# A change to a kernel

A Trainium2 kernel in raw Bass. Each change is traced through the code before it is run; then its result is given, and at the end why.

## The inputs

From the reference program:

~~~python
D_MODEL = 1024
BATCH = 1
SEQ = 512
DEPTH = 1
HEAD_DIM = 64
D_MIX = D_MODEL
A_HEADS = D_MIX // 2 // HEAD_DIM
A_KV = A_HEADS // 4
B_HEADS = D_MIX // 2 // HEAD_DIM
B_KV = B_HEADS // 4
D_A = A_HEADS * HEAD_DIM
D_B = B_HEADS * HEAD_DIM
KV_A = A_KV * HEAD_DIM
KV_B = B_KV * HEAD_DIM
N_HEADS_TOTAL = A_HEADS + B_HEADS
SWA_WINDOW = 128
ATTN_BLOCK = 128
CMP_LEN = 32
CMP_STRIDE = 16
CMP_HIDDEN = 256
SEL_LEN = 64
SEL_TOPK = 16
NSA_WINDOW = 512
NSA_Q_CHUNK = 32
N_NSA_BRANCHES = 3
N_BUCKETS = 32
MAX_DISTANCE = 128
FORCE_BONUS = 1e4
EPS = 1e-6
PROJ_SIZES = (D_A, KV_A, KV_A, D_A,
              D_B, KV_B, KV_B, KV_B, KV_B, KV_B, KV_B, D_B, B_HEADS * N_NSA_BRANCHES)
D_PROJ = sum(PROJ_SIZES)
DEPTH_2 = 2
GRID_W = 64
CTX_LEN = 256
N_MIXERS = 4
NORM_EPS = 1e-6
ROPE_THETA = 10000.0
BLOCK = 128
NEG_INF = -1e30
DIFF_HEADS = D_MODEL // (2 * HEAD_DIM)
DIFF_V_DIM = 2 * HEAD_DIM
DIFF_QK_WIDTH = 2 * DIFF_HEADS * HEAD_DIM
DIFF_V_WIDTH = DIFF_HEADS * DIFF_V_DIM
def setup_inputs(seed=0):
    out = dict(first_inputs(seed))
    for name, value in second_inputs(seed + 1).items():
        if name != "x":
            out[name + "_2"] = value
    return out
def setup_inputs(seed=0):
    import zlib
    import numpy as np
    out = dict(_drawn_inputs(seed))
    spreads = {}
    factors = {'b_ada': 8.0,
     'norm_gain': 5.069,
     'b_nsa_gate': 8.0,
     'q_gain_a': 8.0,
     'k_gain_a': 8.0,
     'sinks': 30.008,
     'q_gain_b': 8.0,
     'k_gain_cmp': 8.0,
     'k_gain_sel': 8.0,
     'k_gain_win': 8.0,
     'cmp_pos_k': 8.0,
     'w_cmp_k1': 4.762,
     'w_cmp_k2': 4.931,
     'rel_bias': 3.548,
     'diff_q_norm_2': 8.0,
     'diff_k_norm_2': 8.0,
     'diff_lam_q1_2': 64.0,
     'diff_lam_k1_2': 64.0,
     'diff_lam_q2_2': 8.0,
     'diff_lam_k2_2': 8.0,
     'diff_subln_2': 30.443,
     'norm2_2': 8.0}
    for name, (base, spread) in spreads.items():
        noise = np.random.default_rng([zlib.crc32(name.encode()), seed]).standard_normal(out[name].shape)
        drawn = base * np.exp(spread * noise) if base else spread * noise
        out[name] = jnp.asarray(drawn.astype(out[name].dtype))
    for name, factor in factors.items():
        out[name] = (out[name] * factor).astype(out[name].dtype)
    return out
~~~

## The kernel

This version passes the check below. Parts that the changes do not touch are left out, as marked.

~~~python
from contextlib import ExitStack
import numpy as np
import concourse.bass as bass
from concourse import mybir
F32 = mybir.dt.float32
F32R = mybir.dt.float32r
ALU = mybir.AluOpType
ACT = mybir.ActivationFunctionType
AX = mybir.AxisListType
P = 128
D = 1024
S = 512
CTX = 256
KEYS = S + CTX
KT = D // P
QT = S // P
HD = 64
FF = 2816
FT = FF // P
NC = (S - 32) // 16 + 1
NCP = 32
# ... lines 22 to 31 left out
V_ADAB, V_POSK, V_POSV = 128, 224, 240
C_ID, C_BLK, C_ONE, C_ROT, C_MASK, C_HOT, C_HEAD, C_COS, C_SIN = 0, 128, 256, 384, 512, 768, 1408, 1424, 1680
C_KEEP = 768
C_ALL = 1936
STAGES = [
    ("x_in", 1, 0, 8, 0, 0),
    ("mods1", 1, 0, 0, 4, 0),
    ("norm_a", 1, 0, 0, 1, 0),
    ("ada_a", 1, 0, 0, 1, 0),
    ("kcvc", 1, 2, 2, 0, 0),
    ("z", 1, 8, 8, 0, 0),
# ... lines 43 to 49 stand in the diff
    ("wo1", 1, 4, 0, 0, 0),
    ("wo2", 1, 4, 0, 0, 0),
    ("ada5", 1, 0, 0, 2, 0),
    ("norm_d", 1, 0, 0, 1, 0),
# ... lines 54 to 68 left out
def starts():
# ... lines 70 to 74 left out
    out["end"] = (g, t, u, n, 0, 0, 0, 0)
    return out
START = starts()
P_Z, P_DIFF, P_UP = START["z"][0], START["diff"][0], START["up0"][0]
# ... lines 79 to 116 left out
TILES = [(g, k, a) for g in range(GROUPS) for k, a in (NEXT_TILES if g else FIRST_TILES)]
# ... lines 118 to 125 left out
def used_by(p):
    b, at = divmod(p - P_DIFF, 2)
# ... lines 128 to 133 left out
def roped_before(n):
    return sum(TILES[m][1] != "V" and TILES[m][2] != 2 for m in range(n))
# ... lines 136 to 148 left out
def splits_at(t):
# ... lines 150 to 152 left out
    for b in range(2, 3 * GROUPS):
        first = min(n for n in range(len(TILES)) if block_of(n) == b - 1) if b > 2 else 2
        out += [2 * b + i for i in range(2) if first + i == t]
    return out
def heads_at(t):
    return {30: [0, 1], 31: [2, 3], 34: [4], 35: [5], 38: [6], STEPS - 1: [7]}.get(t, [])
ATT = [(j, qt, g, 0) for j in range(4) for qt in range(QT) for g in range(2)]
N_A = len(ATT)
ATT += [(4 + j, qt, g, x) for j in range(4) for qt in range(QT) for x in (1, 2) for g in range(2)]
# ... lines 162 to 172 stand in the diff
OUT_STEPS = (0, 1, 3, 4)
def fill_norm(i):
    return sum(FILLS[n][0] != "V" for n in range(i))
def keys_normed(pp):
    return max(2, FILLS.index(("Q", pp - 4)) - 2)
# ... lines 178 to 182 left out
A_SLOTS = 3
def sums_before(n):
    return sum(16 if p[3] else 8 for p in PARTS[:n])
def sums_done(i):
    n, k = divmod(i, KT)
    return sums_before(n) + (2 * k + 2 if PARTS[n][3] else k + 1)
class At:
    def __init__(self, stage, i=0):
        self.g0, self.t0, self.u0, self.n0, self.pg, self.pt, self.pu, self.pn = START[stage]
        self.i, self.stage = i, stage
    def first(self):
        return self.stage in AFTER_NORM and self.i == 0
    def panel(self, j):
        return self.g0 + j + self.pg * self.i
    def tile_round(self, t):
        return (self.t0 + t) // 2 + (self.pt // 2) * self.i
    def small(self, u):
        return self.u0 + u + self.pu * self.i
    def norm(self, n):
        return self.n0 + n + self.pn * self.i
def wait(eng, sem, value):
    if isinstance(value, int) and value <= 0:
        return
    eng.wait_ge(sem, value)
def hybrid_then_diff_conv(nc, ins, consts, dist_rows, dist_table, out):
    with ExitStack() as ctx:
        def sb(name, shape, dt=F32, stack=ctx):
            return stack.enter_context(nc.sbuf_tensor(name, shape, dt))
        def sem(name):
            return ctx.enter_context(nc.semaphore(name))
# ... lines 213 to 218 left out
        CN = sb("CN", [P, C_KEEP])
        VT = sb("VT", [P, 256])
        AW = sb("AW", [P, A_SLOTS, 1024])
        AA = sb("AA", [P, 2, 1024])
        SQ = sb("SQ", [P, 2, S])
        RAW = sb("RAW", [P, 2, S])
        LT = sb("LT", [P, S])
        RS = sb("RS", [P, 2, S])
        SS = sb("SS", [P, S])
        GN = sb("GN", [P, 8])
        CS = sb("CS", [P, 24])
        M1 = sb("M1", [P, 24])
        M2 = sb("M2", [P, 12 * 8])
        MC = sb("MC", [P, 2 * 8])
# ... lines 233 to 238 left out
        GD = sb("GD", [P, 2, HD])
        DS = sb("DS", [P, 116])
        IDENT, BLK, ONES, ROT = (CN[:, c:c + P] for c in (C_ID, C_BLK, C_ONE, C_ROT))
# ... lines 242 to 252 left out
        AC = sb("AC", [P, 1024], F32, one)
# ... lines 254 to 328 left out
        PS = ctx.enter_context(nc.psum_tensor("PS", [P, 8, S], F32))
        SMALL = 7
        SIDE = 1
# ... lines 332 to 340 left out
        tile_done = sem("tile_done")
        acc_free = [sem(f"acc_free{b}") for b in range(2)]
        small_done, small_free = sem("small_done"), sem("small_free")
        sq_ready, raw_ready, rs_ready, nrm_out = sem("sq_ready"), sem("raw_ready"), sem("rs_ready"), sem("nrm_out")
# ... lines 345 to 351 stand in the diff
            "hid_act", "hid_turned", "hid_in", "cmp_k", "cmp_v", "cmp_raw", "cmp_ln", "cmp_sum", "vc_in"))
        dist_out = sem("dist_out")
        h_sq, ss_zero, ss_add = sem("h_sq"), sem("ss_zero"), sem("ss_add")
        ln_rs, ln_scale, ln_t, ln_hi, ln_lo = (sem(n) for n in ("ln_rs", "ln_scale", "ln_t", "ln_hi", "ln_lo"))
# ... lines 356 to 410 left out
        def tile_ready(eng, n):
            if last_of_block(n):
                eng.wait_ge(w_used, used_by(P_DIFF + 2 * block_of(n) + 1))
            else:
                eng.wait_ge(t_done, sum(not last_of_block(m) for m in range(n + 1)))
# ... lines 416 to 420 left out
        def tile_turned(eng, n):
            eng.wait_ge(x_done, TURNS.index(("T", n)) + 1)
        DS_MAX, DS_DEN, DS_DEN1, DS_REC, DS_COEF, DS_OSS, DS_OREC, DS_OT = 0, 8, 16, 18, 20, 24, 32, 40
        DS_OV, DS_ORS, DS_OSC, DS_SS, DS_RS, DS_LN, DS_OLN = 48, 56, 64, 72, 88, 104, 112
        def small(c, n=1):
            return DS[:, c:c + n]
# ... lines 427 to 444 left out
        def wait_accs(eng, stage):
            a = At(stage)
            for t in range(2):
                eng.wait_ge(acc_free[(a.t0 + t) % 2], a.tile_round(t))
# ... lines 449 to 472 left out
        def rows_in(eng, share):
            for v, src in small_rows()[share::2]:
# ... lines 475 to 479 left out
                eng.dma_start(dst, src).then_inc(vec_in, 16)
        @block.sync
        def _(sp):
# ... lines 483 to 491 left out
            def panel(a, j, src, kts=8, cols=P):
                s = a.panel(j) % 2
                wait(sp, w_lo, 2 * (a.panel(j) - 1))
                sp.dma_start(WS[:, s, 0:kts, 0:cols], src).then_inc(w_loaded[s], 16)
# ... lines 496 to 503 left out
            def hidden_in(q):
                w = ins[("w_cmp_k1", "w_cmp_v1")[q // 4]][0][4 * P * (q % 4):4 * P * (q % 4 + 1), :]
                wait(sp, m_lo, q)
                sp.dma_start(MW[:, :, :], w.rearrange("(k p) n -> p k n", p=P)).then_inc(m_loaded, 16)
            def head_pair(a, j, c):
                p = a.panel(j)
                wait(sp, w_lo, 2 * (p - 1))
# ... lines 511 to 538 left out
            for half in range(2):
                for c in range(4):
                    p = At("att").panel(8 + c) if half == 0 else At("w_out2").panel(c)
                    wait(sp, w_lo, 2 * (p - 1))
# ... lines 543 to 547 left out
            def staged(p, *parts):
                wait(sp, w_lo, 2 * (p - 1))
                stage = WS[:, p % 2, :, :].rearrange("p a b -> p (a b)").rearrange("p (k c) -> p k c", k=4)
                for c, n, src in parts:
                    sp.dma_start(stage[:, :, c:c + n], src).then_inc(w_loaded[p % 2], 16)
# ... lines 553 to 592 left out
        def _(pool):
# ... lines 594 to 598 left out
            pool.wait_ge(small_free, At("ada_a").small(0) + 1)
# ... lines 600 to 604 left out
            def load_part(i):
                n, k = divmod(i, KT)
                name, layer, q, _ = PARTS[n]
                if i >= A_SLOTS:
                    pool.wait_ge(part_sum, sums_done(i - A_SLOTS))
                w = ins[name][layer].rearrange("(k p) n -> k p n", p=P)
                pool.dma_start(AW[:, i % A_SLOTS, :], w[k, :, q * D:(q + 1) * D]).then_inc(part_in[i % A_SLOTS], 16)
# ... lines 612 to 619 left out
        def _(pe):
# ... lines 621 to 624 left out
            def take_acc(a, t):
                b = (a.t0 + t) % 2
                second = a.stage in ("up0", "up1") and a.i == 1 or a.stage == "conv_in" and a.i == 0 and 2 <= t < 4
                wait(pe, acc_free[b], a.tile_round(t) - (1 if second else 0))
# ... lines 629 to 631 left out
            def take_small(a, u):
                wait(pe, small_free, a.small(u))
                return small_bank(a)
# ... lines 635 to 668 left out
            def turn_in(a, t, src, n):
                b = take_acc(a, t)
                for tt in range(n):
                    m = tp(PS[:, b, tt * P:(tt + 1) * P], src[:, tt, t * P:(t + 1) * P], IDENT)
                m.then_inc(tile_done, 1)
            def add_up(a, u, sums):
                bank = take_small(a, u)
                for f in range(KT):
                    m = mm(bank[:, f:f + 1], sums[:, f * P:(f + 1) * P], ONES[:, 0:1], start=True, stop=True)
                m.then_inc(small_done, 1)
                return m
# ... lines 680 to 688 stand in the diff
                    m = mm(PS[:, bank, f:f + 1], AA[:, n % 2, f * P:(f + 1) * P], ONES[:, 0:1], start=True, stop=True)
                m.then_inc(small_done, 1)
            def square_sum(stage, count, beside=0):
                a = At(stage)
                pe.wait_ge(ss_add, count - 1)
                wait(pe, small_free, a.small(0) - beside)
                mm(PS[:, SMALL, :], ONES, SS[:, :], start=True, stop=True).then_inc(small_done, 1)
            def head_sum(a, u, n, cols=S, of=None):
                pe.wait_ge(sq_ready, a.norm(n) + 1)
                bank = take_small(a, u)
                mm(bank[:, 0:cols], BLK if of is None else of, SQ[:, (a.n0 + n) % 2, 0:cols],
                   start=True, stop=True).then_inc(small_done, 1)
# ... lines 701 to 703 left out
            for k in range(2):
                take_small(a, k)
                tp(PS[:, SMALL, 0:P], VEC[:, k, :], IDENT).then_inc(small_done, 1)
            pe.wait_ge(row_in, 48)
            for k in range(2):
                take_small(a, 2 + k)
                mm(PS[0:16, SMALL, 0:320], RB[:, :], HOT[:, k * 320:(k + 1) * 320], start=True, stop=True)\
                    .then_inc(small_done, 1)
            pe.wait_ge(x_in, 16)
            sums = At("norm_a")
            take_small(sums, 0)
            def add_square(f):
                pe.wait_ge(h_sq, f + 1)
                m = mm(PS[:, SMALL, :], ONES, SQ[:, f % 2, :], start=(f == 0), stop=(f == KT - 1))
                m.then_inc(ss_add if f < KT - 1 else small_done, 1)
# ... lines 719 to 730 left out
            m.then_inc(small_done, 1)
# ... lines 732 to 779 left out
            def turn_values(a, u):
# ... lines 781 to 783 left out
                m.then_inc(small_done, 1)
# ... lines 785 to 807 left out
            def att_small(name):
                return ATT_SMALLS.index(name)
# ... lines 810 to 829 left out
            def weigh(v):
# ... lines 831 to 833 left out
                if v == 0:
                    pe.wait_ge(small_free, att.small(0))
                elif v < N_A and v % 8 == 0:
                    pe.wait_ge(o_out, v // 8)
                elif v >= N_A and (v - N_A) % 4 == 0:
                    pe.wait_ge(o_out, 4 + (v - N_A) // 4)
                if v == N_A:
                    pe.wait_ge(small_free, att.small(att_small("f4")) + 1)
# ... lines 842 to 847 left out
            def turn_pair(pp):
                pe.wait_ge(o_out, pp + 1 if pp < 4 else 4 + 4 * (pp - 3))
                bank = take_small(att, att_small(f"y{pp}"))
                for qt in range(QT):
                    m = tp(bank[:, qt * P:(qt + 1) * P], ON[:, qt, :], IDENT)
                m.then_inc(small_done, 1)
            def compressed_logits(j):
                pe.wait_ge(nrm_out, att.norm(fill_norm(FILLS.index(("Q", j)))) + 1)
                bank = take_small(att, att_small(f"l{j}"))
# ... lines 857 to 859 left out
                m.then_inc(small_done, 1)
            def compressed_turn(j):
                pe.wait_ge(c_exp, j + 1)
                bank = take_small(att, att_small(f"t{j}"))
                for qt in range(QT):
                    m = tp(bank[0:2 * NCP, qt * P:(qt + 1) * P], CE[:, 2 * qt:2 * qt + 2, :].rearrange("p g n -> p (g n)"), IDENT)
                m.then_inc(small_done, 1)
            def compressed_weigh(j):
                if j == 0:
                    pe.wait_ge(cpt_zero, 1)
                bank = take_small(att, att_small(f"w{j}"))
                both = VCP[:, :, :].rearrange("p g d -> p (g d)")
                for qt in range(QT):
                    m = mm(bank[:, qt * P:(qt + 1) * P], CPT[:, qt * P:(qt + 1) * P], both, start=True, stop=True)
# ... lines 874 to 890 stand in the diff
                elif kind == "f" and FILLS[int(j)][0] == "V":
                    pe.wait_ge(fill_free, int(j) + 1)
                    turn_values(att, att_small(name))
                elif kind == "f":
                    head_sum(att, att_small(name), fill_norm(int(j)))
                elif kind == "y":
                    turn_pair(int(j))
                elif kind == "l":
                    compressed_logits(int(j))
                elif kind == "t":
                    compressed_turn(int(j))
                elif kind == "w":
# ... lines 903 to 908 stand in the diff
                for t in range(2):
                    for tt, x in enumerate((RAW, RS)):
                        flat, f = x[:, :, :].rearrange("p a n -> p (a n)"), 2 * q + t
                        m = tp(bank[:, t * CTX + tt * P:t * CTX + (tt + 1) * P], flat[:, f * P:(f + 1) * P], IDENT)
                m.then_inc(small_done, 1)
            def fill_panel(v):
# ... lines 915 to 917 left out
                if v % 4 == 0:
                    take_panel(att, f)
                    wait(pe, fill_free, f)
# ... lines 921 to 937 left out
            def fill_out(v):
                t, o = divmod(v - OUT_AT, 7)
# ... lines 940 to 945 left out
                m = mix_rows(0, p, t, [OUT_STEPS.index(o)])
# ... lines 947 to 955 left out
            for v in range(N_ATT):
                turn(v)
                if v % 2 and v + 3 < N_ATT:
                    logits(v + 3)
                    logits(v + 4)
                if 0 < v < N_A:
                    fill_panel(v)
                if OUT_AT <= v:
# ... lines 964 to 971 stand in the diff
            def out_part(t, ks):
                p = At("w_out2").panel(t // 2)
                pe.wait_ge(w_lo, 2 * (p + 1))
                if ks[0] == 4:
                    if t == 0:
                        pe.wait_ge(fill_free, 16)
                    elif t >= 6:
# ... lines 979 to 1020 left out
            def turn(what):
# ... lines 1022 to 1031 left out
                for j in range(4):
                    if kind == "O":
                        src = SS[:, j * P:(j + 1) * P]
                    else:
                        c = 2 * P * (j % 2) + P * (j // 2)
                        src = RS[:, turned_before(n) % 2, c:c + P]
# ... lines 1038 to 1041 left out
            def diff_logits(u):
                g, e, qt = parts_of(u)
                if u == 0:
                    for n in range(1, 8):
                        tile_taken(pe, n)
                    pe.wait_ge(x_free, TURNS.index(("T", last_turned(0))) + 1)
                else:
                    pe.wait_ge(d_exp, 2 * u)
                if u and u % 8 == 0:
                    pe.wait_ge(x_free, TURNS.index(("T", last_turned(g))) + 1)
# ... lines 1052 to 1067 left out
            def diff_weigh(u):
# ... lines 1069 to 1072 left out
                if u % 4 == 0:
                    wait(pe, o_taken, u // 4)
# ... lines 1075 to 1140 left out
            for x in range(2):
                pe.wait_ge(wo_res, 8 + WO2_BANK.index(SUM_BANKS[x]) + 1)
# ... lines 1143 to 1193 left out
        def _(act):
# ... lines 1195 to 1214 left out
            def squares(a, t, count, src):
                act.wait_ge(acc_free[acc(a, t)], a.tile_round(t) + 1)
                act.wait_ge(ss_add, count - 2)
                f(SQ[:, t % 2, :], src, ACT.Square).then_inc(h_sq, 1)
            def root(a, u, out_ap, scale, done, cols):
                act.wait_ge(small_done, a.small(u) + 1)
                f(LT[:, 0:cols], PS[:, SIDE if a.stage == "att" else SMALL, 0:cols], ACT.Ln, bias=EPSC[:, 0:1], scale=scale).then_inc(small_free, 1)
                act.wait_ge(small_free, a.small(u) + 1)
# ... lines 1223 to 1226 left out
            def head_square(a, n, src, cols=S):
                f(SQ[:, (a.n0 + n) % 2, 0:cols], src, ACT.Square).then_inc(sq_ready, 1)
            def head_root(a, u, n, cols=S, width=HD):
                wait_norm(act, a, n)
                wait(act, rs_ready, a.norm(n))
# ... lines 1232 to 1248 left out
            for which, name in enumerate(("diff_q_norm_2", "diff_k_norm_2")):
                for half in range(2):
                    src, dst = ins[name][0], GD[:, which, 32 * half:32 * half + 32]
# ... lines 1252 to 1374 left out
            def split_tile(t):
                act.wait_ge(small_free, att.small(ATT_SMALLS.index(f"y{t}")) + 1)
# ... lines 1377 to 1385 left out
            def att_small_taken(name):
# ... lines 1387 to 1392 left out
                elif kind == "c":
                    q = int(j)
                    act.wait_ge(ctx_t, q + 1)
                    act.wait_ge(small_free, att.small(u) + 1)
                    f(CAH[:, 2 * q:2 * q + 2, :].rearrange("p t n -> p (t n)"), LT[:, :], ACT.Copy).then_inc(ctx_hi, 1)
                elif kind == "t":
                    act.wait_ge(small_done, att.small(u) + 1)
                    f(CPT[0:2 * NCP, :], PS[0:2 * NCP, SIDE, :], ACT.Copy).then_inc(small_free, 1)
                elif name == "lam":
                    act.wait_ge(small_done, att.small(u) + 1)
                    f(SM[:, 62:64], PS[:, SIDE, 0:2], ACT.Exp).then_inc(small_free, 1)
            def context_square(t):
                act.wait_ge(ctx_in, 32)
                flat = (RAW, RS)[t][:, :, :].rearrange("p a n -> p (a n)")
                wait(act, ctx_sq, t)
# ... lines 1408 to 1459 left out
            def residual_square(t):
                act.wait_ge(out_res, t + 1)
                wait(act, ss_add, 6 + t)
# ... lines 1463 to 1487 left out
            def norm_half(h):
                for k in range(KT):
                    act.wait_ge(ln_t, 8 + 8 * h + k + 1)
                    f(A2H[:, k, CTX * h:CTX * (h + 1)], RAW[:, k % 2, 0:CTX], ACT.Identity, bias=M2[:, k:k + 1]).then_inc(ln_hi, 1)
                    if h == 0 and k == 3:
                        tile_square(0)
            def tile_square(n):
# ... lines 1495 to 1502 left out
                wait(act, t_sum, turned_before(n))
# ... lines 1504 to 1514 left out
            def take_turned(what):
                act.wait_ge(x_done, TURNS.index(what) + 1)
# ... lines 1517 to 1543 left out
            def take_weighted(u):
                act.wait_ge(d_pt, u + 1)
                wait(act, d_pv, u)
                f(PDT[:, :], FLAT[:, 5 * S:5 * S + KEYS], ACT.Copy).then_inc(d_pto, 1)
            def split_head(hd):
                if hd < 4:
                    tile_ready(act, TILES.index((3, "V", 2)))
                else:
                    act.wait_ge(w_used, At("wo1").g0)
                act.wait_ge(x_free, TURNS.index(("O", hd)) + 1)
# ... lines 1554 to 1615 left out
            for a, _ in passes(act, "conv_in"):
                for j in range(2):
# ... lines 1618 to 1621 left out
                    if not (a.first() and j == 0):
# ... lines 1623 to 1629 left out
        def _(dve):
            tt, ts, stt, copy = dve.tensor_tensor, dve.tensor_scalar, dve.scalar_tensor_tensor, dve.tensor_copy
# ... lines 1632 to 1643 left out
            def add_squares(t, count):
                dve.wait_ge(h_sq, count + 1)
                wait(dve, ss_add, count - 1)
                tt(SS[:, :], SS[:, :], SQ[:, t % 2, :], ALU.add).then_inc(ss_add, 1)
# ... lines 1648 to 1654 stand in the diff
                    before, src = sums_before(n), AW[:, i % A_SLOTS, :]
                    sums, c = AA[:, n % 2, :], (0 if name == "w_ada" else 8) + k
                    step = 2 if with_context else 1
                    dve.wait_ge(part_in[i % A_SLOTS], 16 * (i // A_SLOTS + 1))
                    if k == 0:
                        wait(dve, part_read, n - 1)
                        ts(sums, src, CS[:, c:c + 1], None, ALU.mult).then_inc(part_sum, 1)
# ... lines 1662 to 1673 stand in the diff
                dve.wait_ge(small_done, a.small(u) + 1)
# ... lines 1675 to 1680 stand in the diff
                    dve.wait_ge(ada_loaded[k], 16)
                    if k == 0:
                        m = ts(both, AB[:, k, :], CS[:, k:k + 1], None, ALU.mult)
                        m.then_inc(ada_used, 1)
                    else:
                        dve.wait_ge(ada_used, 2 * k - 1)
                        for half in range(2):
                            c = slice(D * half, D * (half + 1))
                            stt(both[:, c], AB[:, k, c], CS[:, k:k + 1], both[:, c], ALU.mult, ALU.add)\
                                .then_inc(ada_used, 1)
            def layer_norm(L, R, src, hi, lo, tok, scale, shift, gain, rs, n=S, tiles=range(KT)):
                if R is not None:
                    stt(NS[:, :], scale, 1.0, VT[:, gain:gain + 8], ALU.add, ALU.mult).then_inc(ln_scale, 1)
                    dve.wait_ge(ln_scale, R + 1)
                    dve.wait_ge(ln_rs, R + 1)
                def low(k):
                    dve.wait_ge(ln_hi, 8 * L + k + 1)
                    stt(lo[:, k, tok], RAW[:, k % 2, 0:n], shift[:, k:k + 1], hi[:, k, tok].bitcast(F32),
                        ALU.add, ALU.subtract).then_inc(ln_lo, 1)
                for k in tiles:
                    if k >= 2:
                        dve.wait_ge(ln_lo, 8 * L + k - 1)
                    stt(RAW[:, k % 2, 0:n], src[:, k, tok], NS[:, k:k + 1], RS[:, rs, tok], ALU.mult, ALU.mult)\
# ... lines 1704 to 1707 left out
            def take_raw(a, n, src, gain, done, cols=S):
# ... lines 1709 to 1711 left out
                ts(RAW[:, (a.n0 + n) % 2, 0:cols], src, gain, None, ALU.mult).then_inc(done, 1)
# ... lines 1713 to 1719 left out
            for k in range(2):
                dve.wait_ge(small_done, a.small(k) + 1)
                copy(VT[:, k * P:(k + 1) * P], PS[:, SMALL, 0:P]).then_inc(small_free, 1)
            for k in range(2):
                dve.wait_ge(small_done, a.small(2 + k) + 1)
                copy(US[:, k * 320:(k + 1) * 320], PS[0:16, SMALL, 0:320]).then_inc(small_free, 1)
            dve.wait_ge(small_free, a.small(0) + 1)
            for q, (v, factor) in enumerate(((V_QA, 0.125), (V_QB, 0.125), (V_DQ, 0.125), (V_SUB, 1.0 - LAM_INIT))):
                ts(GN[:, q:q + 1], VT[:, v:v + 1], factor, None, ALU.mult).then_inc(gains, 1)
# ... lines 1729 to 1735 left out
            dve.wait_ge(small_done, At("ada_a").small(0) + 1)
            tt(M1[:, 0:16], PS[:, SMALL, 0:16], VT[:, V_BADA:V_BADA + 16], ALU.add).then_inc(small_free, 1)
            dve.wait_ge(small_free, At("ada_a").small(0) + 1)
# ... lines 1739 to 1747 left out
            def add_position(kv):
                dve.wait_ge(t2_in[kv], 64)
                for g in range(2):
                    t2 = T2[:, kv, g, :]
                    src = bass.AP(t2.tensor, t2.offset, [t2.ap[0], [2, 16], [16, NC]])
                    pos = VT[:, V_POSK + 16 * kv:V_POSK + 16 * kv + 16].rearrange("p (m o) -> p m o", o=1)
                    tt(XB[:, kv, :, g, :], src, pos.to_broadcast([P, 16, NC]), ALU.add).then_inc(xb_add, 1)
# ... lines 1755 to 1790 left out
            tt(GT[:, :, :], PS[:, 4, 0:QT * NGATE].rearrange("p (t n) -> p t n", t=QT),
               GBB[:, :].rearrange("p (o n) -> p o n", o=1).to_broadcast([P, QT, NGATE]), ALU.add).then_inc(gate_in, 1)
# ... lines 1793 to 1796 left out
            ts(GT[:, :, :], GT[:, :, :], 1.0, None, ALU.add).then_inc(gate_add, 1)
# ... lines 1798 to 1804 left out
            for j in range(1, 4):
                split(a, 3 + j)
                add_pieces(12 + j, 13 + j)
                if j == 2:
                    dve.wait_ge(cmp_sq, 1)
                    ts(CQ[:, 1, :], PS[:, 6, 0:2 * NC], VT[:, V_KCMP:V_KCMP + 1], None, ALU.mult).then_inc(cmp_raw, 1)
# ... lines 1811 to 1825 left out
            def biased(v):
# ... lines 1827 to 1835 left out
                if x == 0:
                    c0, c1, o = 2 * P - n, 2 * P + 1, n + 1
                    table = TBA[:, pp + 4 * g, c0:c1]
                else:
                    c0, c1, o = 0, n, n
                    table = TBB[:, pp % 2, g, S - n:S]
                dve.tensor_tensor_reduce(ZP[:, v % 4, 0:o], PS[:, ROW + v % ROWS, c0:c1], table, -1.0, 3e38,
                                         ALU.add, ALU.min, SM[:, 4 + v % 4:5 + v % 4]).then_inc(z_max, 1)
# ... lines 1844 to 1847 left out
            def pair_scaled(pp):
                dve.wait_ge(pv_done, 8 * pp + 8)
                dve.wait_ge(o_weight, pp + 1)
                if pp:
                    dve.wait_ge(small_done, att.small(ATT_SMALLS.index(f"y{pp - 1}")) + 1)
                tt(view(ON[:, 0, :], [HD, 8], [1, HD]), view(PS[:, OB, :], [HD, 8], [1, HD]),
                   view(SM[:, 24:32], [1, 8], [0, HD]), ALU.mult).then_inc(o_out, 1)
            def group_weights(n):
                dve.wait_ge(p_exp, N_A + 4 * n + 4)
# ... lines 1857 to 1861 left out
            def group_mixed(n):
                pp, qt, _, _ = ATT[N_A + 4 * n]
                dve.wait_ge(pv_done, N_A + 4 * n + 4)
                dve.wait_ge(o_weight, 4 + 2 * n + 2)
                if qt == 0:
                    dve.wait_ge(c_keep, pp - 3)
                    dve.wait_ge(small_done, att.small(ATT_SMALLS.index(f"y{pp - 1}")) + 1)
                for g in range(2):
                    stt(ON[:, qt, HD * g:HD * (g + 1)], PS[:, OB, HD * g:HD * (g + 1)], SM[:, 36 + g:37 + g], OC[:, qt, g, :],
                        ALU.mult, ALU.add).then_inc(o_first, 1)
# ... lines 1872 to 1876 left out
            def take_pair(pp):
                dve.wait_ge(small_done, att.small(ATT_SMALLS.index(f"y{pp}")) + 1)
                tt(Y[:, pp, :], PS[:, SIDE, :], Y[:, pp, :], ALU.mult).then_inc(small_free, 1)
# ... lines 1880 to 1884 left out
            def compressed_maxima(j):
                u, c = att.small(ATT_SMALLS.index(f"l{j}")), 7 * j
                flat = CE[:, :, :].rearrange("p a n -> p (a n)")
                dve.wait_ge(small_done, u + 1)
                tt(flat, PS[:, SIDE, 0:8 * NCP], CN[:, C_MASK:C_MASK + 8 * NCP], ALU.add).then_inc(small_free, 1)
                dve.wait_ge(small_free, u + 1)
                dve.tensor_reduce(SC[:, 0:8], CE[:, :, :], AX.X, ALU.max).then_inc(c_step, 1)
                dve.wait_ge(c_step, c + 1)
                ts(SC[:, 8:16], SC[:, 0:8], FLOOR, None, ALU.max).then_inc(c_step, 1)
                dve.wait_ge(c_step, c + 2)
                tt(CE[:, :, :], CE[:, :, :], wide(SC[:, 8:16]), ALU.subtract).then_inc(c_step, 1)
            def compressed_weights(j):
                c = 7 * j
                dve.wait_ge(c_exp, j + 1)
                dve.tensor_reduce(SC[:, 16:24], CE[:, :, :], AX.X, ALU.add).then_inc(c_step, 1)
                dve.wait_ge(c_step, c + 4)
                ts(SC[:, 24:32], SC[:, 16:24], 1e-30, None, ALU.max).then_inc(c_step, 1)
# ... lines 1902 to 1907 left out
            def compressed_kept(j):
                dve.wait_ge(c_step, 7 * j + 7)
                dve.wait_ge(small_done, att.small(ATT_SMALLS.index(f"w{j}")) + 1)
                for g in range(2):
                    m = tt(OC[:, :, g, :], view(PS[:, SIDE, HD * g:], [P, QT], [1, HD]),
                           view(SC[:, 40 + g:], [2, QT], [0, HD]), ALU.mult)
                    m.then_inc(small_free if g else c_keep, 1)
            def fill_raw(i):
                n = fill_norm(i)
                kind, c = FILLS[i]
                gain = qb if kind == "Q" else VT[:, V_KSEL + c - 1:V_KSEL + c]
                take_raw(att, n, PS[:, 0, :], gain, fill_free)
            def fill_normed(i):
                kind, c = FILLS[i]
                norm(att, fill_norm(i), QB_T[:, c, :] if kind == "Q" else KN[:, c, :], (fill_free, i + 1))
# ... lines 1923 to 1937 stand in the diff
                    tt(GN[:, 5:6], SM[:, 63:64], SM[:, 62:63], ALU.subtract).then_inc(lam_out, 1)
                    dve.wait_ge(lam_out, 1)
                    ts(GN[:, G_LAM:G_LAM + 1], GN[:, 5:6], LAM_INIT, None, ALU.subtract).then_inc(lam_out, 1)
                elif kind == "l":
                    compressed_maxima(int(j))
                elif kind == "w":
                    compressed_kept(int(j))
                elif kind == "y":
                    take_pair(int(j))
                elif kind == "c":
                    take_context(int(j))
# ... lines 1949 to 1956 stand in the diff
                dve.wait_ge(small_done, u + 1)
                for t in range(2):
                    k = 2 * q + t
                    ts(LT[:, CTX * t:CTX * (t + 1)], PS[:, SIDE, CTX * t:CTX * (t + 1)], NS[:, k:k + 1], MC[:, k:k + 1],
                       ALU.mult, ALU.add).then_inc(small_free if t else ctx_t, 1)
# ... lines 1962 to 1965 left out
            def first_residual(t):
# ... lines 1967 to 1970 left out
                stt(H[:, t, :], PS[:, 0, :], M1[:, 16 + t:17 + t], H[:, t, :], ALU.mult, ALU.add).then_inc(fill_free, 1)
# ... lines 1972 to 1976 left out
            for v in range(N_ATT):
                if v + 2 < N_ATT:
# ... lines 1979 to 1981 left out
                if v and v <= N_A and v % 8 == 0:
                    pair_weights(v // 8 - 1)
                    pair_scaled(v // 8 - 1)
                if v > N_A and v % 4 == 0:
                    group_weights((v - N_A) // 4 - 1)
                    group_mixed((v - N_A) // 4 - 1)
                for name in ATT_SMALLS:
                    if SMALL_AT[name] == v - (2 if name[0] == "w" or name == "lam" else 1):
                        att_small_taken(name)
                    if name[0] == "l" and name != "lam" and SMALL_AT[name] == v - 3:
                        compressed_weights(int(name[1:]))
                    if name[0] == "c" and SMALL_AT[name] == v - 2:
                        split_context(int(name[1:]))
                i = (v - 6) // 4
                if v % 4 == 2 and 0 <= i < 8 and FILLS[i][0] != "V":
                    fill_normed(i)
# ... lines 1998 to 2004 stand in the diff
                    split(att, 9 + (36, 56, 70, 84).index(v))
                if v in SPLIT_AT:
                    split_tile(SPLIT_AT.index(v))
                if v > OUT_AT and (v - OUT_AT) % 7 == OUT_STEPS[-1] + 1:
                    first_residual((v - OUT_AT) // 7)
                if v < N_A and v % 4 == 3 and FILLS[v // 4][0] != "V":
# ... lines 2011 to 2019 left out
            def residual_tile(a, t, per, r, gate, more=True, squared=True):
# ... lines 2021 to 2027 left out
                stt(h, PS[:, b, :], by, h, ALU.mult, ALU.add).then_inc(acc_free[b], 1)
# ... lines 2029 to 2039 left out
            def take_layer_part(stage, u, n, bank=None):
# ... lines 2041 to 2043 left out
                dve.wait_ge(small_done, At(stage).small(u) + 1)
                c = 8 * (n - 1)
                tt(M2[:, c:c + 8], PS[:, bank, 0:8], VT[:, V_ADAB + c:V_ADAB + c + 8], ALU.add).then_inc(part_read, 1)
                dve.wait_ge(part_read, n + 1)
                dve.memset(MARK[:, 0:1], 0.0).then_inc(small_free, 1)
            def rope_tables():
                dve.wait_ge(rope_in, 32)
                ts(GD[:, 0, :], GD[:, 0, :], 0.125, None, ALU.mult).then_inc(tables, 1)
# ... lines 2052 to 2094 left out
            def tile_sum(n):
# ... lines 2096 to 2099 left out
                dve.tensor_reduce(small(DS_SS + 8 * (c % 2), 8), SQ[:, 0, :].rearrange("p (h d) -> p h d", d=HD), AX.X,
                                  ALU.add).then_inc(t_sum, 1)
# ... lines 2102 to 2109 left out
            def tile_rope(n):
# ... lines 2111 to 2124 left out
                xm, t1, rot = RAW[:, 0, :], RAW[:, 1, :], LT[:, :]
# ... lines 2126 to 2141 left out
            def mixed(u):
# ... lines 2143 to 2148 left out
                stt(E[:, 0, :], E[:, 1, :], small(DS_COEF + u % 2), E[:, 0, :], ALU.mult, ALU.add).then_inc(d_out, 1)
# ... lines 2150 to 2157 left out
            def out_scale(hd):
# ... lines 2159 to 2162 left out
                if hd:
                    dve.wait_ge(x_done, TURNS.index(("O", hd - 1)) + 1)
# ... lines 2165 to 2169 left out
            def out_residual(t, half, bank):
                if t % 2:
                    dve.wait_ge(w_used, At("wo1").g0 + 4 * half + t // 2 + 1)
# ... lines 2173 to 2176 left out
                stt(H[:, t, :], PS[:, bank, :], M2[:, 16 + t:17 + t], H[:, t, :], ALU.mult, ALU.add).then_inc(wo_res, 1)
# ... lines 2178 to 2268 left out
            for a, _ in passes(dve, "conv_in"):
                for j in range(2):
# ... lines 2271 to 2278 left out
                    for tap in range(3):
                        wt = VT[:, bass.ds(2 * a.i + (V_CONV + 8 * tap + j), 1)]
                        if tap == 0:
                            ts(CV[:, j, :], CU[:, j, 0:S], wt, None, ALU.mult).then_inc(c_tap, 1)
# ... lines 2283 to 2297 left out
def constants():
# ... lines 2299 to 2305 left out
    end = np.arange(NCP)[None, None, :] * 16 + 31
# ... lines 2307 to 2321 left out
    for tile in range(QT):
        for half in range(2):
            for pair in range(2):
                at = P * (tile // 2) + HD * half + 32 * (tile % 2) + 16 * pair
# ... lines 2326 to 2336 left out
def kernel(**inputs):
# ... lines 2338 to 2341 left out
    for name in _INS:
        a = np.ascontiguousarray(inputs[name])
        arrays[f"in_{name}"] = a
        ins[name] = nc.dram_tensor(f"in_{name}", a.shape, mybir.dt.from_np(a.dtype), kind="ExternalInput").ap()
# ... lines 2346 to 2353 left out
~~~

## The check

Each version is built for the chip and then run in the instruction-level simulator with its race detector on. The run must end, and the outputs must be finite and agree with the reference within bounds. A version can fail by a data race, a semaphore race, a deadlock, NaN or inf, wrong values, a read of memory that it has not written, or a refusal by the build. The simulator fills memory that was never written with NaN and refuses most reads of bytes that still belong to an earlier tile.

## Change 1, to the kernel above

~~~diff
--- before.py
+++ after.py
@@ -43,7 +43,7 @@
     ("ada_gate", 1, 0, 0, 1, 0),
     ("gate", 1, 1, 1, 0, 0),
     ("kvq", 1, 6, 6, 6, 5),
-    ("att", 1, 12, 0, 38, 6),
+    ("att", 1, 12, 0, 36, 6),
     ("w_out2", 1, 4, 0, 0, 0),
     ("norm_b", 1, 0, 0, 1, 0),
     ("diff", 1, 24, 0, 0, 0),
@@ -162,11 +162,11 @@
 N_ATT = len(ATT)
 FILLS = [("Q", 0), ("K", 1), ("V", 1), ("K", 2), ("V", 2), ("Q", 1), ("Q", 2), ("Q", 3)]
 SMALL_AT = {f"f{i}": 4 * i + 4 for i in range(8)}
-SMALL_AT.update({"e0": 1, "e1": 2, "y0": 11, "y1": 19, "l0": 22, "t0": 25, "y2": 27, "w0": 33, "y3": 35, "g0": 37, "g1": 41, "c0": 54, "c1": 63, "c2": 66, "c3": 86})
-for _j in range(1, 4):
-    _b = N_A + 16 * _j
-    SMALL_AT.update({f"l{_j}": _b - 8, f"t{_j}": _b - 5, f"w{_j}": _b, f"y{3 + _j}": _b + 3})
-SMALL_AT.update({"h0": 70, "lam": 74, "y7": N_ATT})
+SMALL_AT.update({"e": 3, "y0": 10, "l0": 14, "y1": 18, "t0": 22, "y2": 26, "w0": 30, "y3": 35})
+SMALL_AT.update({"l1": 40, "t1": 43, "g": 47, "w1": 49, "y4": 52, "c0": 54})
+SMALL_AT.update({"l2": 56, "t2": 59, "c1": 61, "w2": 64, "y5": 67, "c2": 69})
+SMALL_AT.update({"l3": 72, "t3": 75, "h": 78, "w3": 80, "y6": 83, "c3": 86, "lam": 89, "y7": N_ATT})
+SUMS_AT = {"e": (1, True, {0: 4, 1: 4, 2: 4, 3: 4}), "g": (2, True, {44: 4, 45: 4, 46: 4, 47: 4}), "h": (3, False, {76: 3, 77: 3, 78: 2})}
 ATT_SMALLS = sorted(SMALL_AT, key=lambda name: SMALL_AT[name])
 SPLIT_AT = [36, 37, 38, 39, 53, 69, 85]
 OUT_AT = 40
@@ -345,7 +345,7 @@
         ada_loaded = [sem(f"ada_loaded{k}") for k in range(KT)]
         ada_used = sem("ada_used")
         part_in = [sem(f"part_in{s}") for s in range(A_SLOTS)]
-        part_sum, part_read, part_cread = sem("part_sum"), sem("part_read"), sem("part_cread")
+        part_sum, part_read = sem("part_sum"), sem("part_read")
         cs_ready, gains, rows_out, table_in = sem("cs_ready"), sem("gains"), sem("rows_out"), sem("table_in")
         m_loaded, m_hi, m_lo, m_used = (sem(n) for n in ("m_loaded", "m_hi", "m_lo", "m_used"))
         hid_act, hid_turned, hid_in, cmp_k, cmp_v, cmp_raw, cmp_ln, cmp_sum, vc_in = (sem(n) for n in (
@@ -680,9 +680,6 @@
             def add_part(a, u, n):
                 pe.wait_ge(part_sum, sums_before(n + 1))
                 add_up(a, u, AA[:, n % 2, :])
-            def add_context(a, u, n):
-                pe.wait_ge(part_sum, sums_before(n + 1))
-                add_up(a, u, AC[:, :])
             def add_beside(a, u, n, bank):
                 pe.wait_ge(part_sum, sums_before(n + 1))
                 for f in range(KT):
@@ -874,17 +871,7 @@
                 m.then_inc(small_done, 1)
             def att_small_work(name):
                 kind, j = name[0], name[1:]
-                if name == "e0":
-                    add_part(att, att_small("e0"), 1)
-                elif name == "e1":
-                    add_context(att, att_small("e1"), 1)
-                elif name == "g0":
-                    add_part(att, att_small("g0"), 2)
-                elif name == "g1":
-                    add_context(att, att_small("g1"), 2)
-                elif name == "h0":
-                    add_part(att, att_small("h0"), 3)
-                elif name == "lam":
+                if name == "lam":
                     pe.wait_ge(lam_mul, 2)
                     bank = take_small(att, att_small("lam"))
                     mm(bank[:, 0:2], ONES, SM[:, 60:62], start=True, stop=True).then_inc(small_done, 1)
@@ -903,6 +890,20 @@
                     compressed_weigh(int(j))
                 elif kind == "c":
                     turn_context(int(j))
+            def att_sums(v):
+                for name, (n, with_context, groups) in SUMS_AT.items():
+                    if v not in groups:
+                        continue
+                    first = sum(groups[w] for w in groups if w < v)
+                    if first == 0:
+                        pe.wait_ge(part_sum, sums_before(n + 1))
+                        take_small(att, att_small(name))
+                    for f in range(first, first + groups[v]):
+                        sums = AC[:, :] if f >= KT else AA[:, n % 2, :]
+                        at = f % KT * P
+                        m = mm(PS[:, SIDE, f:f + 1], sums[:, at:at + P], ONES[:, 0:1], start=True, stop=True)
+                    if v == max(groups):
+                        m.then_inc(small_done, 1)
             def turn_context(q):
                 pe.wait_ge(ctx_out, 2)
                 bank = take_small(att, att_small(f"c{q}"))
@@ -964,8 +965,9 @@
                     fill_out(v)
                 if v:
                     weigh(v - 1)
+                att_sums(v)
                 for name in ATT_SMALLS:
-                    if SMALL_AT[name] == v:
+                    if SMALL_AT[name] == v and name not in SUMS_AT:
                         att_small_work(name)
             weigh(N_ATT - 1)
             turn_pair(7)
@@ -1648,7 +1650,7 @@
             def clear_squares(k):
                 dve.memset(SS[:, :], 0.0).then_inc(ss_zero, 1)
                 dve.wait_ge(ss_zero, k - 1)
-            def add_pieces(first, end):
+            def add_pieces(first, end, later=False):
                 for i in range(first, end):
                     n, k = divmod(i, KT)
                     name, _, _, with_context = PARTS[n]
@@ -1662,12 +1664,18 @@
                     else:
                         dve.wait_ge(part_sum, before + step * (k - 1) + 1)
                         stt(sums, src, CS[:, c:c + 1], sums, ALU.mult, ALU.add).then_inc(part_sum, 1)
-                    if with_context and k == 0:
-                        wait(dve, part_cread, n - 1)
-                        ts(AC[:, :], src, CS[:, 16:17], None, ALU.mult).then_inc(part_sum, 1)
-                    elif with_context:
-                        dve.wait_ge(part_sum, before + 2 * k)
-                        stt(AC[:, :], src, CS[:, 16 + k:17 + k], AC[:, :], ALU.mult, ALU.add).then_inc(part_sum, 1)
+                    if with_context and not later:
+                        add_context_piece(i)
+            def add_context_piece(i):
+                n, k = divmod(i, KT)
+                src = AW[:, i % A_SLOTS, :]
+                if k == 0:
+                    if n == 2:
+                        dve.wait_ge(small_free, At("att").small(ATT_SMALLS.index("e")) + 1)
+                    ts(AC[:, :], src, CS[:, 16:17], None, ALU.mult).then_inc(part_sum, 1)
+                else:
+                    dve.wait_ge(part_sum, sums_before(n) + 2 * k)
+                    stt(AC[:, :], src, CS[:, 16 + k:17 + k], AC[:, :], ALU.mult, ALU.add).then_inc(part_sum, 1)
             def take_part(a, u, v, dst, at, read):
                 def cut(x, c, n):
                     return x[:, c:c + n] if isinstance(c, int) else x[:, bass.ds(c, n)]
@@ -1675,6 +1683,10 @@
                 bank = PS[:, SIDE if a.stage == "att" else SMALL, :]
                 tt(cut(dst, at, 4), bank[:, 0:4], cut(VT, v, 4), ALU.add).then_inc(read, 1)
                 tt(cut(dst, at + 4, 4), bank[:, 4:8], cut(VT, v + 4, 4), ALU.add).then_inc(small_free, 1)
+            def take_both(u, v, at):
+                dve.wait_ge(small_done, At("att").small(u) + 1)
+                tt(M2[:, at:at + 8], PS[:, SIDE, 0:8], VT[:, v:v + 8], ALU.add).then_inc(part_read, 1)
+                tt(MC[:, at:at + 8], PS[:, SIDE, 8:16], VT[:, v:v + 8], ALU.add).then_inc(small_free, 1)
             def add_ada():
                 both = AA[:, :, :].rearrange("p a n -> p (a n)")
                 for k in range(KT):
@@ -1923,15 +1935,11 @@
             def att_small_taken(name):
                 kind, j = name[0], name[1:]
                 u = ATT_SMALLS.index(name)
-                if name == "e0":
-                    take_part(att, u, V_ADAB, M2, 0, part_read)
-                elif name == "e1":
-                    take_part(att, u, V_ADAB, MC, 0, part_cread)
-                elif name == "g0":
-                    take_part(att, u, V_ADAB + 8, M2, 8, part_read)
-                elif name == "g1":
-                    take_part(att, u, V_ADAB + 8, MC, 8, part_cread)
-                elif name == "h0":
+                if name == "e":
+                    take_both(u, V_ADAB, 0)
+                elif name == "g":
+                    take_both(u, V_ADAB + 8, 8)
+                elif name == "h":
                     take_part(att, u, V_ADAB + 16, M2, 16, part_read)
                 elif name == "lam":
                     dve.wait_ge(small_free, att.small(u) + 1)
@@ -1949,8 +1957,7 @@
             def take_context(q):
                 u = att.small(ATT_SMALLS.index(f"c{q}"))
                 if q == 0:
-                    dve.wait_ge(part_cread, 2)
-                    dve.wait_ge(small_free, att.small(ATT_SMALLS.index("g1")) + 1)
+                    dve.wait_ge(small_free, att.small(ATT_SMALLS.index("g")) + 1)
                     stt(NS[:, :], MC[:, 8:16], 1.0, VT[:, V_N1:V_N1 + 8], ALU.add, ALU.mult).then_inc(ctx_scale, 1)
                     dve.wait_ge(ctx_scale, 1)
                 wait(dve, ctx_lo, q)
@@ -1998,7 +2005,9 @@
                 if v % 4 == 1 and v < N_A:
                     split(att, v // 4 + 1)
                 if 4 <= v <= 32 and v % 4 == 0:
-                    add_pieces(16 + (v - 4) // 4, 17 + (v - 4) // 4)
+                    add_pieces(16 + (v - 4) // 4, 17 + (v - 4) // 4, True)
+                if 6 <= v <= 34 and v % 4 == 2:
+                    add_context_piece(16 + (v - 6) // 4)
                 if 38 <= v <= 66 and v % 4 == 2:
                     add_pieces(24 + (v - 38) // 4, 25 + (v - 38) // 4)
                 if v in (36, 56, 70, 84):
~~~

### Trace

1. The hunks in order.
- `STAGES`: the `att` small count goes from 38 to 36.
- `SMALL_AT`: a new timetable. `e0`/`e1` become `e`, `g0`/`g1` become `g`, and `h0` becomes `h`. `SUMS_AT` spreads their matmuls over steps.
- Semaphore `part_cread` is removed.
- `add_context` and the five PE branches are removed. `att_sums` is added, writing PSUM bank SIDE=1, columns 0 to 15, from AA and AC.
- The PE loop calls `att_sums(v)` after `weigh` and skips those names in the small loop.
- `add_pieces` gains `later`. `add_context_piece` writes AC and increments `part_sum`.
- `take_both` reads SIDE 0:16 and writes M2 and MC.
- `att_small_taken` and `take_context` use the new names and waits.
- DVE loop: context pieces move to v = 6, 10, ..., 34.

2. Is 36 the right count? There are eight f entries, then e,y0,l0,y1,t0,y2,w0,y3 (16 in all), l1,t1,g,w1,y4,c0 (22), l2,t2,c1,w2,y5,c2 (28), and l3,t3,h,w3,y6,c3,lam,y7 (36). The steps are 3,4,8,10,12,14,16,18,20,22,24,26,28,30,32,35,40,43,47,49,52,54,56,59,61,64,67,69,72,75,78,80,83,86,89,96, all distinct. The count matches `STAGES`, so later `small_done` and `small_free` bases agree.

3. Can another small user take bank 1 in the middle of a group? e runs over v=0..3 and f0 is at 4. g runs over 44..47, between t1 (43) and w1 (49). h runs over 76..78, between t3 (75) and w3 (80). The bank is taken once, at `first == 0`, and the PE meets smalls in index order. The counts are e 16, g 16 and h 3+3+2=8. `m.then_inc(small_done, 1)` fires only at `max(groups)`. The Trainium skill's PSUM page says that `first_mm` clears bits and not data. Each column is a single finished matmul, so repeated `start=True` loses nothing.

4. Is bank 1 free at v=0, one step earlier than before? It was an accumulator bank in `kvq`. `take_small` waits `small_free >= att.small(0)`, so all six kvq smalls are released. `turn(0)` stands earlier in PE order, and step 0's softmax input comes from `biased`, issued by DVE after its kvq reads of the accumulator banks. `part_sum >= sums_before(2)` also needs piece 15, which DVE adds in the kvq loop at j=3 (`add_pieces(12 + j, 13 + j)`). The exact waits at lines 947-955 are left out. The printed chain leaves no old reader, and no deadlock, since DVE reaches piece 15 before its att loop.

5. AA reuse. Piece 16 (n=2, k=0) at DVE v=4 writes AA[0] after `wait(dve, part_read, 1)`. Piece 24 (n=3) at v=38 writes AA[1], which e reads, and waits `part_read` 2. `take_both` gives the second count only after `small_done` of e, which covers all sixteen matmuls. Later `take_layer_part` expects n+1 counts. e, g and h still add one each, so that agrees.

6. AC reuse without `part_cread`. The first context piece of n=2 runs at v=6 and waits `small_free >= att.small(index("e")) + 1`. That increment sits on the MC read of SIDE, after `small_done` of e, so PE has finished reading AC. For n=1 there is no earlier reader. The last n=2 piece is 23 at v=34. g waits `part_sum >= sums_before(3)` at PE v=44 and reads AC until 47. The n=3 part adds no context, as its `SUMS_AT` entry and its eight sums state.

7. Does splitting the two sums break the `part_sum` numbering? The order is AA16 at v=4 (before+1), AC16 at v=6 (+2), AA17 at v=8 (+3), AC17 at v=10 (+4), ..., AC23 at v=34 (+16). AA17 waits before+1 and AC17 waits before+2. AC23 waits before+14, which is AC22. All increments come from one strict FIFO engine in the old sequence. Slot reuse waits `sums_done(i)` = before+2k+2, so AW slot i%3 survives until its delayed context read. Piece 19 at v=16 needs AC16 at v=6, which is already done. `add_context_piece` needs no `part_in` wait of its own, because the AA piece before it waited on the same slot's load.

8. MC readers. `take_context(0)` at DVE v=55 waits `small_free` past g. That increment is on the MC[:,8:16] write, and e's write of MC[:,0:8] is older in the same count. The read is ordered after both writes. M2 parts are written before `part_read` or `small_free` as before.

9. Can the new steps deadlock? The step for e: DVE v=4 first needs logits 6, issued at PE v=3 before e ends, then takes e. PE v=4 then gets f0's bank. The step for w0: it is taken at DVE v=32 after `pair_scaled(3)`, which needs `pv_done` 32. That comes from `weigh(31)`, placed before f7 in PE step 32. It also needs y2 (26) and `o_weight` 4. f7 then takes the bank. ACT's order of the exponents that `o_weight` needs against f7's root is in omitted lines. DVE takes f7 only at v=34, and nothing printed shows a circle.

10. y4 at 52: DVE v=52 runs `group_mixed(4)`, which waits `small_done` of y4. PE step 52 needs biased(52) from DVE v=50, issues `weigh(51)`, then y4. y4 needs o_out 8 (DVE v=48) and w1's release (DVE v=51). No circle. `c_keep` 2 also comes at v=51. ACT `split_tile(4)` at 53 waits for y4's take at DVE v=53, where the take loop precedes the split. y5: o_out 12 at v=64, PE 67, needed at DVE 68. y6: o_out 16 at 80, PE 83, needed at 84.

11. OC and CE reuse. Kept(1) at v=51 follows the group read at 48, kept(2) at 66 follows 64, and kept(3) at 82 follows 80. Each precedes its next reader (52, 68, 84). OC from w0 is written at 32 and read at 36. CE is rewritten by l1 only after `small_done` of l1, which is later than t0 in PE order. CPT is likewise guarded: t1's `small_done` follows w0.

12. l0 moved to 14. Its query is fill 0, normalised at DVE v=6 and guarded by `nrm_out`. Compressed keys come from before the att loop, and lines 857-859 are left out. The V fills f2 (12) and f4 (20) still have two steps before the next small. c0 to c3 keep the `ctx_lo` and `ctx_out` waits, and LT is rewritten only after the previous split. lam at 89 is taken at DVE 91 after ACT's increment.

13. Weighing. Counts, reuse guards and cycles all close on printed lines. What remains open are omitted ACT steps and any omitted use of the old names. The riskiest new access is the delayed AC overwrite at v=6, closed by `dve.wait_ge(small_free, At("att").small(ATT_SMALLS.index("e")) + 1)`. The forecast is that the version passes.

Verdict before the run: it passes the check (chance of passing: 80 in 100).

### Result

The version passed the check. It also gave the right result on a Trainium2 chip.

## Why change 1 passed

A near version failed with a data race:

~~~text
PsumBankConflict: PSUM bank conflict (core 0): DVE READ(PS) and the earlier PE WRITE(PS) both use PSUM bank 1, partitions 0-31, and nothing orders them: the earlier instruction is PE instruction #654 and engine DVE is only synchronized with PE instructions through #647.
Prior Instruction I-1651 :  PE Matmult out=[dt.float32@PS_set+527:[[4096, 128], [1, 1]]] in=[dt.float32@CN_set+256:[[768, 128], [1, 1]], dt.float32@AC_set+896:[[1024, 128], [1, 128]]] start_tensor_calc=True stop_tensor_calc=True tile_size=(128, 128) tile_position=(0, 0)  update:S[small_done]++1
[cut]
~~~

From that version to this one:

~~~diff
--- before.py
+++ after.py
@@ -1685,5 +1685,5 @@
                 tt(cut(dst, at + 4, 4), bank[:, 4:8], cut(VT, v + 4, 4), ALU.add).then_inc(small_free, 1)
             def take_both(u, v, at):
-                dve.wait_ge(small_done, u + 1)
+                dve.wait_ge(small_done, At("att").small(u) + 1)
                 tt(M2[:, at:at + 8], PS[:, SIDE, 0:8], VT[:, v:v + 8], ALU.add).then_inc(part_read, 1)
                 tt(MC[:, at:at + 8], PS[:, SIDE, 8:16], VT[:, v:v + 8], ALU.add).then_inc(small_free, 1)
~~~

The easiest place to break is the new DVE read of the sums that PE collects in bank 1 (`SIDE`). `att_sums` puts `small_done` only on the last matmul of a group. `att_small_taken` passes `take_both` a local index, `u = ATT_SMALLS.index(name)`, which is 0 for e and 18 for g. The semaphore counts smalls from the kernel's start, and `At.small` adds the base `self.u0`. The line `dve.wait_ge(small_done, At("att").small(u) + 1)` therefore waits for this group's own increment.

The near version waited on `u + 1`. For e that is 1, already met by the first transpose of `VEC`. Its message shows the result: DVE reads bank 1 while the PE matmul to offset 527 is unordered. Offset 527 is 512 + 15, the sixteenth column, and AC offset 896 is 7 * 128. So it is the last context matmul of e or g, likely e. DVE was synchronized only through PE #647, short of #654.

The rule comes from the code (absolute semaphore counts) and from the message. The Trainium skill's PSUM page adds that accesses by two engines to one bank and quadrant must be semaphore-guarded. With the right wait, the `part_read` wait before AA's reuse and the `small_free` wait before AC's reuse also mean that PE has finished the matmuls of e, and with them its reads of AA and AC.

The trace in hindsight. The forecast was right. The deciding fact is used in step 5, "only after `small_done` of e", and step 6 builds on it. The claim is true, but the trace never quoted the wait in `take_both` or set the local index against the base in `At("att").small(u)`, the one point where the near version differs. Recounted: 36 smalls, e at index 0 and g at 18, sums of 16, 16 and 8, AC23 waiting at before+14. Step 4 (bank 1 at v=0), step 9 (ACT order) and step 12 (compressed keys) rested partly on left-out lines. The passing runs settle the order doubts for the simulator, and the chip gave the right result.

To carry over. When a new helper waits on a semaphore that counts over the whole kernel, check that a local index handed to it is turned into the absolute count before the wait; a too-small value is already met and guards nothing.
